# A change to a kernel

A Trainium2 kernel in raw Bass. Each change is traced through the code before it is run; then its result is given, and at the end why.

## The inputs

From the reference program:

~~~python
D_MODEL = 1024
BATCH = 1
SEQ = 512
DEPTH = 1
HEAD_DIM = 64
SWA_Q_HEADS = 8
SWA_KV_HEADS = 2
SWA_WINDOW = 128
FOX_HEADS = 8
BLOCK = 128
ROPE_THETA = 10000.0
N_EXPERTS = 32
TOP_K = 4
D_FF_EXPERT = D_MODEL
SWIGLU_LIMIT = 7.0
SWIGLU_ALPHA = 1.702
EPS = 1e-6
NEG = -1e30
ATTN_SCALE = HEAD_DIM ** -0.5
SWA_Q_W = SWA_Q_HEADS * HEAD_DIM
SWA_KV_W = SWA_KV_HEADS * HEAD_DIM
FOX_W = FOX_HEADS * HEAD_DIM
IN_SPLITS = (SWA_Q_W, SWA_KV_W, SWA_KV_W, FOX_W, FOX_W, FOX_W, FOX_HEADS, 2 * D_MODEL)
IN_W = SWA_Q_W + 2 * SWA_KV_W + 3 * FOX_W + FOX_HEADS + 2 * D_MODEL
kernel_name = "hybrid_swa_sink_fox_moe_block"
_drawn_inputs = setup_inputs
def setup_inputs(seed: int = 0) -> dict:
    key = jax.random.key(seed)
    ks = jax.random.split(key, 24)
    f32 = jnp.float32
    def nrm(k, shape, scale):
        return jax.random.normal(k, shape, f32) * scale
    L = DEPTH
    return {
        "x": nrm(ks[0], (BATCH, SEQ, D_MODEL), 1.0),
        "positions": (jnp.arange(SEQ, dtype=jnp.int32)[None, :]
                      + jax.random.randint(ks[1], (BATCH, 1), 0, 4096, dtype=jnp.int32)),
        "norm1_g": 1.0 + nrm(ks[2], (L, D_MODEL), 0.02),
        "w_in": nrm(ks[3], (L, D_MODEL, IN_W), D_MODEL ** -0.5),
        "b_forget": 3.0 + nrm(ks[4], (L, FOX_HEADS), 0.5),
        "b_gate": nrm(ks[5], (L, 2 * D_MODEL), 0.02),
        "q_norm_swa": 1.0 + nrm(ks[6], (L, HEAD_DIM), 0.02),
        "k_norm_swa": 1.0 + nrm(ks[7], (L, HEAD_DIM), 0.02),
        "sinks": nrm(ks[8], (L, SWA_Q_HEADS), 0.5),
        "q_norm_fox": 1.0 + nrm(ks[9], (L, HEAD_DIM), 0.02),
        "k_norm_fox": 1.0 + nrm(ks[10], (L, HEAD_DIM), 0.02),
        "w_o_swa": nrm(ks[11], (L, SWA_Q_W, D_MODEL), SWA_Q_W ** -0.5),
        "w_o_fox": nrm(ks[12], (L, FOX_W, D_MODEL), FOX_W ** -0.5),
        "w_out": nrm(ks[13], (L, D_MODEL, D_MODEL), D_MODEL ** -0.5),
        "norm2_g": 1.0 + nrm(ks[14], (L, D_MODEL), 0.02),
        "w_router": nrm(ks[15], (L, D_MODEL, N_EXPERTS), D_MODEL ** -0.5),
        "b_router": nrm(ks[16], (L, N_EXPERTS), 0.01),
        "w_gate_up": nrm(ks[17], (L, N_EXPERTS, D_MODEL, 2 * D_FF_EXPERT), D_MODEL ** -0.5),
        "b_gate_up": nrm(ks[18], (L, N_EXPERTS, 2 * D_FF_EXPERT), 0.01),
        "w_down": nrm(ks[19], (L, N_EXPERTS, D_FF_EXPERT, D_MODEL), D_FF_EXPERT ** -0.5),
        "b_down": nrm(ks[20], (L, N_EXPERTS, D_MODEL), 0.01),
    }
def setup_inputs(seed=0):
    import zlib
    import numpy as np
    out = dict(_drawn_inputs(seed))
    spreads = {}
    factors = {'b_gate': 4.408,
     'q_norm_swa': 3.457,
     'k_norm_swa': 3.969,
     'sinks': 31.057,
     'k_norm_fox': 3.563,
     'b_gate_up': 8.0,
     'b_down': 8.0}
    for name, (base, spread) in spreads.items():
        noise = np.random.default_rng([zlib.crc32(name.encode()), seed]).standard_normal(out[name].shape)
        drawn = base * np.exp(spread * noise) if base else spread * noise
        out[name] = __import__('jax').numpy.asarray(drawn.astype(out[name].dtype))
    for name, factor in factors.items():
        out[name] = (out[name] * factor).astype(out[name].dtype)
    return out
~~~

## The kernel

This version passes the check below. Parts that the changes do not touch are left out, as marked.

~~~python
from contextlib import ExitStack
import numpy as np
import concourse.bass as bass
from concourse import mybir
F32 = mybir.dt.float32
F32R = mybir.dt.float32r
BF16 = mybir.dt.bfloat16
I32 = mybir.dt.int32
ALU = mybir.AluOpType
ACT = mybir.ActivationFunctionType
AX = mybir.AxisListType
P = 128
HD = 64
# ... lines 14 to 19 left out
SCALE = HD ** -0.5
GW = 256
GROUP = 32
N_GROUPS = 3
SLOTS = GROUP * N_GROUPS
# ... lines 25 to 29 left out
def bc(ap, axis, n):
    new = ap.unsqueeze(axis)
    shape = list(new.shape)
    shape[axis] = n
    return new.broadcast_to(shape)
def hybrid_block(nc, x, positions, norm1_g, w_in, b_forget, b_gate, q_norm_swa, k_norm_swa, sinks,
                 q_norm_fox, k_norm_fox, w_o_swa, w_o_fox, w_out, norm2_g, w_router, b_router,
                 w_gate_up, b_gate_up, w_down, b_down, out):
    T, D = x.shape[1:]
    NB, KD = T // P, D // P
    HF = b_forget.shape[1]
# ... lines 41 to 45 left out
    E, F = w_gate_up.shape[1], w_down.shape[2]
# ... lines 47 to 62 left out
    ITEMS = 2 * E + 2
    PAIRS = E // 2 - 1
    MAX_PAIRS = PAIRS + -(-MAX_EXTRA // 2)
# ... lines 66 to 70 left out
    with ExitStack() as ctx:
        base = (nc.sbuf_base + 63) // 64 * 64
# ... lines 73 to 82 left out
            def put(self, name, shape, dt=F32):
                size = int(np.prod(shape[1:])) * (2 if dt == BF16 else 4)
                t = nc.alloc_sbuf_tensor_at(name, shape, dt, offset=self.at)
                Region.offset[name] = self.at
                self.at += (size + 31) // 32 * 32
                assert self.at <= self.end, (name, self.at - self.end)
                return t
        def in_place_of(old, name, shape, dt=F32):
            return nc.alloc_sbuf_tensor_at(name, shape, dt, offset=Region.offset[old])
        K = 1024
        stage, hold = Region(48 * K), Region(48 * K)
        xreg, r1, r2, work, const = Region(16 * K), Region(32 * K), Region(36 * K), Region(10 * K), Region(17 * K)
# ... lines 95 to 121 left out
        x_tok = xreg.put("x_tok", [P, NB, D])
# ... lines 123 to 133 left out
        h2T = r1.put("h2T", [P, KD, T])
        h2n = r1.put("h2n", [P, NB, D])
        tok = r2.put("tok", [P, NB, QKV])
        r2.rewind()
# ... lines 138 to 155 stand in the diff
        ang_k = work.put("ang_k", [P, NB, HD // 2])
# ... lines 157 to 167 left out
        lgT = work.put("lgT", [P, T])
        HN = SWA_H + FOX_H
        ident = const.put("ident", [P, P])
        ident_b = const.put("ident_b", [P, P], BF16)
        mask_b = const.put("mask_b", [P, 2, P], BF16)
        upto = const.put("upto", [P, T])
# ... lines 174 to 178 left out
        tok_f = const.put("tok_f", [P, NB])
        minus_b = const.put("minus_b", [P, P], BF16)
        levels = const.put("levels", [P, LEVELS])
        first_place = const.put("first_place", [P, ITEMS])
        low_place = const.put("low_place", [P, ITEMS])
        end_place = const.put("end_place", [P, ITEMS])
        place_of = const.put("place_of", [P, 2])
# ... lines 186 to 197 stand in the diff
        bgu = const.put("bgu", [P, E, 2 * KD])
        eyes = const.put("eyes", [P, E])
        c_rows = const.put("c_rows", [P, T], F32R)
# ... lines 201 to 210 left out
        sink_bc = const.put("sink_bc", [P, HQ])
# ... lines 212 to 217 stand in the diff
        pos_f = const.put("pos_f", [P, NB])
# ... lines 219 to 224 left out
        b_dn = [in_place_of("upto", "b_dn0", [P, D // 2]), in_place_of("c_rows", "b_dn1", [P, D // 2])]
        gateT = in_place_of("hs_sum", "gateT", [P, P])
        lg = in_place_of("mask_b", "lg", [P, NB, E])
        r_gt = in_place_of("iota_i", "r_gt", [P, NB, E])
# ... lines 229 to 243 stand in the diff
        ext_ex = r2.put("ext_ex", [P, E])
# ... lines 245 to 257 left out
        big_col = r2.put("big_col", [E, 1])
# ... lines 259 to 271 stand in the diff
        dn_odd01 = r1.put("dn_odd01", [P, 2, 2 * D])
        gu_tok = r1.put("gu_tok", [P, N_GROUPS, F // 2])
# ... lines 274 to 288 stand in the diff
        w_ob_v = w_o_fox[0].rearrange("(k p) n -> p k n", p=P)
# ... lines 290 to 292 left out
        def sem(name):
            return ctx.enter_context(nc.semaphore(name))
# ... lines 295 to 301 left out
        consts, ident_done, squared = sem("consts"), sem("ident_done"), sem("squared")
# ... lines 303 to 321 left out
        h2_ready, h2_stored = sem("h2_ready"), sem("h2_stored")
        h2T_ps, h2T_out = sem("h2T_ps"), [sem("h2T_out0"), sem("h2T_out1")]
        logits_ps, r_shifted, r_exp, picked = sem("logits_ps"), sem("r_shifted"), sem("r_exp"), sem("picked")
        lgT_ps, lgT_ready = sem("lgT_ps"), sem("lgT_ready")
# ... lines 326 to 332 stand in the diff
        extra_ready, extra_ps_done, tables = sem("extra_ready"), sem("extra_ps_done"), sem("tables")
        row_sum, gates_step = sem("row_sum"), sem("gates_step")
        sel_ready, list_ps, idx_ready, xg_in = sem("sel_ready"), sem("list_ps"), sem("idx_ready"), sem("xg_in")
        xT_ps, xT_ready = sem("xT_ps"), sem("xT_ready")
        gu_used = [sem(f"gu_used{q}") for q in range(KD // 2)]
        bank_done, rows_kept, gu_turned, gu_out = sem("bank_done"), sem("rows_kept"), sem("gu_turned"), sem("gu_out")
# ... lines 339 to 354 stand in the diff
            return gu_head[:, k, :] if k < 6 else gu_tail[:, k - 6, :]
        def dn_chunk(i, j):
            return (dn_odd01[:, j, :] if j < 2 else (dn_odd2, dn_odd3)[j - 2][:, :]) if i % 2 else dn_even[:, j, :]
        def every_second(t):
            return slice(t // 2 * 2 * P + t % 2, (t // 2 + 1) * 2 * P, 2)
# ... lines 360 to 372 left out
        def _(sp):
            for c in range(NB):
                sp.dma_start(x_tok[:, c, :], x_v[:, c, :]).then_inc(x_in[c], 16)
            for g in range(G_END):
                if g >= 2:
                    sp.wait_ge(split_lo, g - 1)
                dst, s = st_w[:, g % 2], stage_in[g % 2]
# ... lines 380 to 422 left out
            sp.wait_ge(split_lo, G_END)
            load_gu(0, 3)
            sp.wait_ge(group_done, G_END)
            for j in range(4):
                load_dn(0, 0, j)
            for c in range(NB):
                sp.wait_ge(h2_ready, c + 1)
# ... lines 430 to 436 stand in the diff
                if q < KD // 2 - 1:
                    sp.wait_ge(gu_used[q], counted(2, i, pair))
                else:
                    sp.wait_ge(bank_done, counted(5, groups_before(i), pair))
# ... lines 441 to 444 left out
            n_pairs = sp.value_load(pairs[0:1, 0:1], min_val=PAIRS, max_val=MAX_PAIRS)
            with sp.Fori(0, n_pairs) as pair:
                for i in (2, 3):
# ... lines 448 to 450 left out
                        load_gu(e, q)
# ... lines 452 to 457 stand in the diff
            def then(ins):
                steps[0] += 1
                ins.then_inc(pool_step, 1)
                pool.wait_ge(pool_step, steps[0])
            g = nc.gpsimd
            then(g.memset(ident[:, :], 0.0))
            then(g.affine_select(out=ident[:, :], in_=ident[:, :], compare_op=ALU.not_equal, fill=1.0,
                                 base=0, pattern=[[-1, P]], channel_multiplier=1))
# ... lines 466 to 479 left out
            g.affine_select(out=upto[:, 0:P], in_=upto[:, 0:P], compare_op=ALU.is_ge, fill=0.0,
                            base=0, pattern=[[1, P]], channel_multiplier=-1)
# ... lines 482 to 485 left out
            g.affine_select(out=mask_b[:, 1, :], in_=mask_b[:, 1, :], compare_op=ALU.is_ge, fill=NEG,
                            base=0, pattern=[[-1, P]], channel_multiplier=1)
            for row in range(0, P, 32):
                then(g.affine_select(out=c_pick[:, :], in_=c_pick[:, :], compare_op=ALU.not_equal, fill=1.0,
                                     base=-row, pattern=[[-1, HF]], channel_multiplier=1))
# ... lines 491 to 508 left out
            for c in range(NB):
# ... lines 510 to 570 stand in the diff
            act.dma_start(vec_rows[0:8, :], norm1_g[0].rearrange("(r c) -> r c", c=P)).then_inc(rows_in, 16)
# ... lines 572 to 588 left out
            for k in range(KD):
                act.wait_ge(hT_ps, k + 1)
                sc.activation(hT_h[:, k, :], ps[:, k % 4, :], ACT.Identity,
                              scale=vcol[:, k:k + 1]).then_inc(hT_hi, 1)
# ... lines 593 to 691 left out
            def keep_rows(i, pair=None):
                if i > 0:
                    act.wait_ge(gu_turned, counted(5, groups_before(i), pair))
                for n in range(groups(i)):
                    act.wait_ge(bank_done, counted(5, groups_before(i) + n + 1, pair))
                    sc.copy(gu_tok[:, n, :], ps[:, n, :]).then_inc(rows_kept, 1)
            def sigmoid(i, pair=None):
                s = slice(0, groups(i) * GROUP)
                act.wait_ge(g_ready, counted(2, i + 1, pair))
                if i > 0:
                    act.wait_ge(gs_ready, counted(2, i, pair))
# ... lines 703 to 732 stand in the diff
            v = nc.vector
            steps = [0]
            def then(ins):
                steps[0] += 1
                ins.then_inc(dve_step, 1)
                dve.wait_ge(dve_step, steps[0])
# ... lines 739 to 763 left out
            dve.wait_ge(consts, 1)
            v.tensor_reduce(eyes[:, :], ident[:, :].rearrange("p (a e) -> p e a", e=E), AX.X, ALU.add)
            row = tok_f[:, 0:1]
# ... lines 767 to 781 stand in the diff
            v.tensor_copy(ekey_row[:, :], iota_f[0:E, 0:E])
            then(v.tensor_copy(ekey_col[:, :], tok_f[0:E, 0:1]))
# ... lines 784 to 939 left out
# ... lines 940 to 948 stand in the diff
            dve.wait_ge(logits_ps, 1)
# ... lines 950 to 979 left out
            def item(i, pair):
                return slice(i, i + 1) if pair is None else bass.ds(pair * 2 + i, 1)
# ... lines 982 to 999 left out
            def then_gates(ins, i, step, pair):
                ins.then_inc(gates_step, 1)
                dve.wait_ge(gates_step, counted(4, 2 * i + step, pair))
            def index(i, pair=None):
# ... lines 1004 to 1021 stand in the diff
                if i > 0:
                    dve.wait_ge(a_ready, counted(2, i, pair))
                for n in range(groups(i)):
                    s = slice(n * GROUP, (n + 1) * GROUP)
                    halves = ps[:, n, :].rearrange("p (a k s) -> p a k s", a=2, s=GROUP)
                    dve.wait_ge(gu_turned, counted(5, groups_before(i) + n + 1, pair))
# ... lines 1028 to 1032 left out
                v.tensor_scalar(act_u[:, :, rows], act_u[:, :, rows], LIMIT, -LIMIT, ALU.min, ALU.max).then_inc(u_ready, 1)
                dve.wait_ge(sig_ready, counted(2, i + 1, pair))
                v.tensor_tensor(act_g[:, :, rows], act_g[:, :, rows], act_s[:, :, rows], ALU.mult).then_inc(gs_ready, 1)
                dve.wait_ge(gs_ready, counted(2, i + 1, pair))
                dve.wait_ge(u_ready, counted(2, i + 1, pair))
                if i > 0:
# ... lines 1039 to 1050 stand in the diff
                    dve.wait_ge(bdn_ps, m + 1)
                    v.tensor_tensor(x_tok[:, c, n0:n0 + 512], x_tok[:, c, n0:n0 + 512], ps[:, 4 + m % 2, :],
                                    ALU.add).then_inc(bdn_out, 1)
# ... lines 1054 to 1071 left out
            then(v.tensor_copy(row_tab[:, :, :, 3], r_ex[:, :, :]))
            v.tensor_tensor(row_tab[:, :, :, 4], r_ex[:, :, :], row_tab[:, :, :, 3], ALU.subtract).then_inc(rows0_ready, 1)
            dve.wait_ge(order_ps, 1)
# ... lines 1075 to 1086 stand in the diff
            then(v.tensor_reduce(ext[:, :], over[:, :, :], AX.X, ALU.add))
            then(v.tensor_tensor_scan(ext_in[:, :], ext[:, :], zeros[:, :], 0.0, ALU.add, ALU.add))
            then(v.tensor_tensor(ext_ex[:, :], ext_in[:, :], ext[:, :], ALU.subtract))
# ... lines 1090 to 1117 left out
            v.tensor_scalar(pairs[:, :], pairs_f[:, :], float(PAIRS), None, ALU.add).then_inc(items_ready, 1)
            dve.wait_ge(items_ready, 1)
            e = dve.value_load(experts[0:1, 2:3], min_val=0, max_val=E - 1)
            pick(2, e)
# ... lines 1122 to 1131 stand in the diff
                for i in (1, 2):
# ... lines 1133 to 1147 stand in the diff
            pe.wait_ge(rows_in, 64)
            pe.transpose(ps[:, 6, 0:32], vec_rows[:, :], ident[0:32, 0:32]).then_inc(rows_ps, 1)
# ... lines 1150 to 1371 left out
            for c in range(NB):
                dst = ps[:, 6, c * E:(c + 1) * E]
# ... lines 1374 to 1383 left out
            def lists(i, pair=None):
                pe.wait_ge(sel_ready, counted(2, i + 1, pair))
                if i > 0:
                    pe.wait_ge(idx_ready, counted(2, i, pair))
                for a in (0,) if i % 2 else (0, 1):
# ... lines 1389 to 1406 stand in the diff
                for m in (2 * c, 2 * c + 1):
                    if m >= 2:
                        pe.wait_ge(bdn_out, m - 1)
                    pe.matmul(ps[:, 4 + m % 2, :], gateT[c * E:(c + 1) * E, :],
                              b_dn[m % 2][c * E:(c + 1) * E, :], start=True, stop=True).then_inc(bdn_ps, 1)
            def gate_up(i, pair=None):
# ... lines 1413 to 1415 left out
                for k in range(KD):
                    if k % 2 == 0:
                        pe.wait_ge(gu_in[k // 2], counted(32, i * 16 + 16, pair))
                    for n in range(groups(i)):
                        for j in range(4):
                            ins = pe.matmul(ps[j * GROUP:(j + 1) * GROUP, n, :], xT[:, k, n * GROUP:(n + 1) * GROUP],
                                            gu_chunk(k)[:, j * 512:(j + 1) * 512], start=(k == 0), stop=(k == KD - 1))
                        if k == KD - 1:
# ... lines 1424 to 1429 stand in the diff
                        bias_rows((k + 1) // 2)
# ... lines 1431 to 1438 left out
            def turn_gate_up(i, pair=None):
                for n in range(groups(i)):
                    pe.wait_ge(rows_kept, counted(5, groups_before(i) + n + 1, pair))
                    out_v = ps[:, n, :].rearrange("p (j c s) -> p c j s", j=4, c=4)
                    for c in range(4):
                        ins = pe.transpose(out_v[:, c], gu_tok[:, n, every_second(c)], ident[:, :])
# ... lines 1445 to 1464 stand in the diff
            pe.wait_ge(sel_ready, 1)
# ... lines 1466 to 1477 left out
            pe.wait_ge(idx_ready, 1)
            for a in (0, 1):
                for c in range(NB):
                    ins = pe.matmul(list_v[:, a, 2:5], sel[:, c, a, :], row_tab[:, c, 0, 2:5], start=(c == 0), stop=(c == NB - 1))
# ... lines 1482 to 1492 stand in the diff
            with pe.Fori(0, n_pairs) as pair:
# ... lines 1494 to 1506 stand in the diff
def kernel(**inputs):
# ... lines 1508 to 1520 left out
~~~

## The check

Each version is built for the chip and then run in the instruction-level simulator with its race detector on. The run must end, and the outputs must be finite and agree with the reference within bounds. A version can fail by a data race, a semaphore race, a deadlock, NaN or inf, wrong values, a read of memory that it has not written, or a refusal by the build. The simulator fills memory that was never written with NaN and refuses most reads of bytes that still belong to an earlier tile. The race detector takes semaphore waits and drains, with what follows from them, as order. Queue order serves between TensorE's matmuls and transposes, except in the row-tile case below; on another engine it does not order a compute instruction's write after an earlier compute instruction's read, whatever the distance. It also counts as data races, when nothing orders them, two engines on one PSUM bank and 32-partition quadrant, reads included; two matmuls from different row tiles of one tiling mode into one bank and quadrant; and two Pool instructions in which different Q7 cores both read or both write the same 16 partitions, the cores being counted from each operand's start partition. A wait on an engine's compute instruction covers its earlier compute instructions. Most reads of SBUF or PSUM bytes last written under another tensor's name are refused, padding included.

## Change 1, to the kernel above

~~~diff
--- before.py
+++ after.py
@@ -138,18 +138,14 @@
         mT_h = r2.put("mT_h", [P, KD, T], F32R)
         mT_l = r2.put("mT_l", [P, KD, T], F32R)
         r2.rewind()
-        xg_a = r2.put("xg_a", [P, D // 2])
-        xg_b = r2.put("xg_b", [HD, D // 2])
+        xg = r2.put("xg", [SLOTS, D])
         xT = r2.put("xT", [P, KD, SLOTS])
         aT = r2.put("aT", [P, KD, SLOTS])
-        y_a = r2.put("y_a", [P, D // 2])
-        y_b = r2.put("y_b", [HD, D // 2])
-        r2.at -= D * 4
-        r2.at += D * 4
-        y_odd = r2.put("y_odd", [HD, D // 2])
+        y_at = r2.at
+        y_hi = [r2.put(f"y_hi{n}", [P, D // 2], F32R) for n in range(3)]
+        y_lo = [r2.put(f"y_lo{n}", [P, D // 2], F32R) for n in range(3)]
+        y_end = r2.at
         sel = r2.put("sel", [P, NB, 2, P], BF16)
-        slot_of = r2.put("slot_of", [P, 2, P])
-        slot_i = r2.put("slot_i", [P, 2, P], I32)
         c_hi = work.put("c_hi", [P, T], F32R)
         lf = work.put("lf", [P, NB, P])
         ang = work.put("ang", [P, NB, HD // 2])
@@ -186,12 +182,10 @@
         limits = const.put("limits", [E, E])
         x_limit = const.put("x_limit", [E, 1])
         above = const.put("above", [P, 3])
-        in_row = const.put("in_row", [P, 1])
         zeros = const.put("zeros", [P, E])
         place_rank = const.put("place_rank", [E, E])
         ekey_row = const.put("ekey_row", [E, E])
         ekey_col = const.put("ekey_col", [E, 1])
-        warm_b = const.put("warm_b", [P, T], BF16)
         inv = const.put("inv", [P, HD // 2])
         vcol = const.put("vcol", [P, 32])
         g2_near = const.put("g2_near", [P, KD])
@@ -212,6 +206,7 @@
         sink_neg = const.put("sink_neg", [P, HQ])
         brt = const.put("brt", [P, E])
         w_rt = const.put("w_rt", [P, KD, E])
+        warm_b = const.put("warm_b", [P, T], BF16)
         g_sw = const.put("g_sw", [P, 2, HD])
         g_fx = const.put("g_fx", [P, 2])
         pos_i = const.put("pos_i", [P, NB], I32)
@@ -229,15 +224,28 @@
         r_eq = in_place_of("g_sw", "r_eq", [P, NB, E])
         r_in = in_place_of("mx", "r_in", [P, NB, E])
         r_ex = in_place_of("den", "r_ex", [P, NB, E])
+        put_even, put_even_b = in_place_of("upto", "put_even", [P, T], F32R), in_place_of("c_rows", "put_even_b", [P, T], F32R)
+        put_odd = in_place_of("w_rt", "put_odd", [P, T], F32R)
+        token_of = in_place_of("lgT", "token_of", [P, T])
+        row_tab = r2.put("row_tab", [P, NB, E, 5], BF16)
+        row_now = r2.put("row_now", [P, NB, 5], BF16)
+        slot_tab = r2.put("slot_tab", [P, NB, E])
+        experts = r2.put("experts", [1, ITEMS], I32)
+        pairs = r2.put("pairs", [1, 1], I32)
+        idx_g = r2.put("idx_g", [SLOTS, 1], I32)
+        row_f = r2.put("row_f", [P, 2])
+        put_row = r2.put("put_row", [P, 3])
+        row_all = r2.put("row_all", [P, ITEMS, 2])
+        slot_of = r2.put("slot_of", [P, 2, P])
+        assert r2.at <= r2.start + 28 * K, r2.at - r2.start
+        r2.at = y_at
         top8 = r2.put("top8", [P, NB, 8])
         need = r2.put("need", [P, NB])
         zsum = r2.put("zsum", [P, NB])
         sel_b = r2.put("sel_b", [P, NB, E], BF16)
         sign_b = r2.put("sign_b", [P, NB, E], BF16)
-        slot_tab = r2.put("slot_tab", [P, NB, E])
-        row_tab = r2.put("row_tab", [P, NB, E, 5], BF16)
-        row_now = r2.put("row_now", [P, NB, 5], BF16)
-        row_f = r2.put("row_f", [P, 2])
+        slot_i = r2.put("slot_i", [P, 2, P], I32)
+        token_i = r2.put("token_i", [P, T], I32)
         cnt = r2.put("cnt", [P, E])
         ext = r2.put("ext", [P, E])
         ext_in = r2.put("ext_in", [P, E])
@@ -259,13 +267,7 @@
         big_row = r2.put("big_row", [P, E])
         past = r2.put("past", [1, E // 2])
         pairs_f = r2.put("pairs_f", [1, 1])
-        experts = r2.put("experts", [1, ITEMS], I32)
-        pairs = r2.put("pairs", [1, 1], I32)
-        idx_g = r2.put("idx_g", [P, 2], I32)
-        idx_s = r2.put("idx_s", [P, 2], I32)
-        idx_all = r2.put("idx_all", [P, ITEMS, 2], I32)
-        gate_all = r2.put("gate_all", [P, ITEMS, 2])
-        assert r2.at <= r2.start + 28 * K
+        assert r2.at <= y_end
         r2.rewind(28 * K)
         dn_odd2 = r2.put("dn_odd2", [P, 2 * D])
         r1.rewind()
@@ -274,15 +276,14 @@
         act_g = r1.put("act_g", [P, KD, SLOTS])
         act_u = r1.put("act_u", [P, KD, SLOTS])
         act_s = r1.put("act_s", [P, KD, SLOTS])
+        gate_all = r1.put("gate_all", [P, ITEMS, 2])
         ps = ctx.enter_context(nc.psum_tensor("ps", [P, 8, 512], F32))
-        xT_a = ps[:, 6, :].rearrange("p (k s) -> p k s", k=KD)
-        xT_b = ps[:, 7, 0:256].rearrange("p (k s) -> p k s", k=KD)
+        xT_a = ps[:, 6, 0:5 * SLOTS].rearrange("p (k s) -> p k s", k=5)
+        xT_b = ps[:, 7, 0:3 * SLOTS].rearrange("p (k s) -> p k s", k=3)
         list_v = ps[:, 3, 0:10].rearrange("p (a n) -> p a n", a=2)
         cnt_col, order_row, big_ps = ps[0:E, 4, 64:65], ps[0:1, 0, 0:E], ps[:, 0, E:2 * E]
         extra_ps = ps[:, 3, 128:128 + 3 * E].rearrange("p (a x) -> p a x", a=3)
         h2_dram = nc.dram_tensor("h2_dram", (T, D), F32, kind="Internal").ap()
-        h2_rows = h2_dram.rearrange("t (h n) -> (t h) n", h=2)
-        out_rows = out[0].rearrange("t (h n) -> (t h) n", h=2)
         x_v = x[0].rearrange("(c p) d -> p c d", p=P)
         w_in_v = w_in[0].rearrange("(k p) n -> p k n", p=P)
         w_oa_v = w_o_swa[0].rearrange("(k p) n -> p k n", p=P)
@@ -326,7 +327,6 @@
         place_ps, gates_ready, gateT_ps, gateT_ready = (sem("place_ps"), sem("gates_ready"), sem("gateT_ps"),
                                                         sem("gateT_ready"))
         bdn_ps, bdn_out = sem("bdn_ps"), sem("bdn_out")
-        acc_set = [sem(f"acc_set{c}") for c in range(NB)]
         items_ready, slots_ready = sem("items_ready"), sem("slots_ready")
         ranked, order_ps, order_ready = sem("ranked"), sem("order_ps"), sem("order_ready")
         cnt_ps, gates0_ps, rows0_ready = sem("cnt_ps"), sem("gates0_ps"), sem("rows0_ready")
@@ -339,16 +339,16 @@
         g_ready, u_ready, sig_ready, gs_ready = sem("g_ready"), sem("u_ready"), sem("sig_ready"), sem("gs_ready")
         a_ready = sem("a_ready")
         dn_used = [sem(f"dn_used{j}") for j in range(4)]
-        y_odd_ready, ya_ready, yb_ready, y_free = sem("y_odd_ready"), sem("ya_ready"), sem("yb_ready"), sem("y_free")
-        idx_s_ready, added, turn = sem("idx_s_ready"), sem("added"), sem("turn")
+        y_high, y_kept, put_ready = sem("y_high"), sem("y_kept"), sem("put_ready")
+        sums_ps, sums_added, y_used, out_done = sem("sums_ps"), sem("sums_added"), sem("y_used"), sem("out_done")
+        row_copied, turn = sem("row_copied"), sem("turn")
+        x_raw, token_ready = sem("x_raw"), sem("token_ready")
         def groups(i):
             return N_GROUPS - i % 2
         def groups_before(i):
             return 3 * i - i // 2
         def lists_before(i):
             return 2 * i - i // 2
-        def bigs_before(i):
-            return i - i // 2
         def counted(per_pair, at, pair):
             return at if pair is None else pair * per_pair + at
         def gu_chunk(k):
@@ -430,7 +430,7 @@
                 sp.dma_start(h2_dram[c * P:(c + 1) * P, :], h2n[:, c, :]).then_inc(h2_stored, 16)
             sp.wait_ge(order_ready, 1)
             e1 = sp.value_load(experts[0:1, 1:2], min_val=0, max_val=E - 1)
-            sp.wait_ge(xg_in, 32)
+            sp.wait_ge(xg_in, 16)
             for j in range(4):
                 load_dn(e1, 1, j)
             def gu_free(q, i, pair=None):
@@ -452,6 +452,10 @@
                     for j in range(4):
                         sp.wait_ge(dn_used[j], counted(2, i - 1, pair))
                         load_dn(e, i, j)
+            for c in range(NB):
+                sp.wait_ge(sums_added, n_pairs * 4 + (c + 6))
+                sp.dma_start(out[0, c * P:(c + 1) * P, :], x_tok[:, c, :]).then_inc(out_done, 16)
+            sp.wait_ge(out_done, 16 * NB)
         @block.gpsimd
         def _(pool):
             steps = [0]
@@ -510,61 +514,60 @@
                 pool.wait_ge(hs_var, c + 1)
                 g.tensor_tensor(hs_r[:, c, :], hs_sum[:, c, :], minus_half[:, c, :], ALU.pow).then_inc(hs_rstd, 1)
             pool.wait_ge(group_done, G_END)
-            g.iota(slot_i[:, 0, :], pattern=[[GROUP, 2], [0, 2], [1, GROUP]], base=0, channel_multiplier=0)
+            g.iota(slot_i[:, 0, :], pattern=[[0, 2], [1, 2 * GROUP]], base=0, channel_multiplier=0)
             then(g.iota(slot_i[:, 1, :], pattern=[[0, 4], [1, GROUP]], base=2 * GROUP, channel_multiplier=0))
             g.tensor_copy(slot_of[:, :, :], slot_i[:, :, :]).then_inc(slots_ready, 1)
             pool.wait_ge(var_ready, 2)
             g.tensor_tensor(rstd[:, 1, :], ssq[:, 1, :], minus_half[:, 0, 0:NB], ALU.pow).then_inc(rstd_ready, 1)
-            def gather(small):
-                g.indirect_dma_start(out=xg_a[:, :], out_offset=None, in_=h2_rows[:, :],
-                                     in_offset=bass.IndirectOffsetOnAxis(ap=idx_g[:, 0:1], axis=0)).then_inc(xg_in, 16)
-                if not small:
-                    g.indirect_dma_start(out=xg_b[:, :], out_offset=None, in_=h2_rows[:, :],
-                                         in_offset=bass.IndirectOffsetOnAxis(ap=idx_g[0:HD, 1:2], axis=0)).then_inc(xg_in, 16)
-            def add_rows(i, pair=None):
-                small = i % 2
-                col = slice(i, i + 1) if pair is None else bass.ds(pair * 2 + i, 1)
-                pool.wait_ge(consts, 1)
-                pool.wait_ge(ya_ready, counted(2, i + 2, pair))
-                if not small:
-                    pool.wait_ge(yb_ready, counted(1, bigs_before(i) + 2, pair))
-                n = 1 if small else 2
-                g.tensor_copy(idx_s[:, 0:n], idx_all[:, col, 0:n].rearrange("p a n -> p (a n)")).then_inc(idx_s_ready, 1)
-                pool.wait_ge(idx_s_ready, counted(2, i + 1, pair))
-                pool.sem_inc(turn, 1)
-                pool.wait_ge(consts, 1)
-                g.indirect_dma_start(out=out_rows[:, :],
-                                     out_offset=bass.IndirectOffsetOnAxis(ap=idx_s[:, 0:1], axis=0),
-                                     in_=y_a[:, :], in_offset=None, compute_op=ALU.add).then_inc(added, 16)
-                if not small:
-                    g.indirect_dma_start(out=out_rows[:, :],
-                                         out_offset=bass.IndirectOffsetOnAxis(ap=idx_s[0:HD, 1:2], axis=0),
-                                         in_=y_b[:, :], in_offset=None, compute_op=ALU.add).then_inc(added, 16)
-                pool.wait_ge(added, counted(48, 16 * lists_before(i + 1), pair))
-                pool.sem_inc(y_free, 1)
-            pool.sem_inc(y_free, 1)
+            pool.wait_ge(logits_ps, 1)
+            then(g.iota(token_i[:, :], pattern=[[1, T]], base=0, channel_multiplier=0))
+            then(g.tensor_copy(token_of[:, :], token_i[:, :]))
+            def gather(i):
+                n = 2 * GROUP if i % 2 else SLOTS
+                g.indirect_dma_start(out=xg[0:n, :], out_offset=None, in_=h2_dram[:, :],
+                                     in_offset=bass.IndirectOffsetOnAxis(ap=idx_g[0:n, 0:1], axis=0)).then_inc(xg_in, 16)
+            def put(table, n):
+                g.tensor_scalar(table[:, :], token_of[:, :], put_row[:, n:n + 1], None, ALU.is_equal).then_inc(put_ready, 1)
             pool.wait_ge(h2_stored, 16 * NB)
             pool.wait_ge(idx_ready, 1)
-            gather(False)
+            gather(0)
             pool.wait_ge(idx_ready, 2)
-            pool.wait_ge(xT_ps, 1)
-            gather(True)
+            pool.wait_ge(x_raw, 1)
+            gather(1)
             pool.wait_ge(idx_ready, 3)
-            pool.wait_ge(xT_ps, 2)
-            gather(False)
-            for c in range(NB):
-                pool.wait_ge(acc_set[c], 16)
+            pool.wait_ge(x_raw, 2)
+            gather(2)
             pool.wait_ge(items_ready, 1)
             n_pairs = pool.value_load(pairs[0:1, 0:1], min_val=PAIRS, max_val=MAX_PAIRS)
+            pool.wait_ge(bdn_ps, 8)
+            g.memset(y_hi[2][:, :].bitcast(F32), 0.0)
+            then(g.memset(y_lo[2][:, :].bitcast(F32), 0.0))
+            g.tensor_copy(put_odd[:, :], y_lo[2][:, :].bitcast(F32)).then_inc(put_ready, 1)
+            then(g.tensor_copy(put_row[:, 1:3], row_all[:, 0, :]))
+            put(put_even, 1)
+            put(put_even_b, 2)
             with pool.Fori(0, n_pairs) as pair:
-                for i in (1, 2):
-                    pool.wait_ge(idx_ready, pair * 2 + (i + 3))
-                    pool.wait_ge(xT_ps, pair * 2 + (i + 2))
-                    pool.sem_inc(turn, 1)
-                    gather(i % 2 == 1)
-                    add_rows(i - 1, pair)
-            add_rows(0, n_pairs)
-            add_rows(1, n_pairs)
+                pool.wait_ge(idx_ready, pair * 2 + 4)
+                pool.wait_ge(x_raw, pair * 2 + 3)
+                pool.sem_inc(turn, 1)
+                gather(1)
+                pool.wait_ge(y_used, pair + 2)
+                g.tensor_copy(put_row[:, 0:1], row_all[:, bass.ds(pair * 2 + 1, 1), 0:1].rearrange("p a n -> p (a n)"))
+                g.tensor_copy(put_row[:, 1:3], row_all[:, bass.ds(pair * 2 + 2, 1), :].rearrange("p a n -> p (a n)")).then_inc(row_copied, 1)
+                pool.wait_ge(row_copied, pair + 1)
+                pool.sem_inc(turn, 1)
+                put(put_odd, 0)
+                put(put_even, 1)
+                put(put_even_b, 2)
+                pool.wait_ge(idx_ready, pair * 2 + 5)
+                pool.wait_ge(x_raw, pair * 2 + 4)
+                pool.sem_inc(turn, 1)
+                gather(2)
+            pool.wait_ge(y_used, n_pairs + 2)
+            g.tensor_copy(put_row[:, 0:1], row_all[:, bass.ds(n_pairs * 2 + 1, 1), 0:1].rearrange("p a n -> p (a n)")).then_inc(row_copied, 1)
+            pool.wait_ge(row_copied, n_pairs + 1)
+            pool.sem_inc(turn, 1)
+            put(put_odd, 0)
         @block.scalar
         def _(act):
             sc = nc.scalar
@@ -703,30 +706,26 @@
                 sc.activation(act_s[:, :, s], act_g[:, :, s], ACT.Sigmoid, scale=ALPHA).then_inc(sig_ready, 1)
             def weigh(i, pair=None):
                 col = slice(i, i + 1) if pair is None else bass.ds(pair * 2 + i, 1)
-                act.wait_ge(consts, 1)
                 act.wait_ge(dn_used[3], counted(2, i + 1, pair))
-                act.wait_ge(y_free, counted(2, i + 1, pair))
-                if i % 2 == 0:
-                    sc.activation(y_odd[:, :], ps[HD:P, 5, :], ACT.Identity,
-                                  scale=gate_all[HD:P, col, 1:2].rearrange("p a n -> p (a n)")).then_inc(y_odd_ready, 1)
-                sc.activation(y_a[:, :], ps[:, 4, :], ACT.Identity,
-                              scale=gate_all[:, col, 0:1].rearrange("p a n -> p (a n)")).then_inc(ya_ready, 1)
-            for c in range(NB):
-                act.wait_ge(bdn_out, 2 * c + 2)
-                act.dma_start(out[0, c * P:(c + 1) * P, :], x_tok[:, c, :]).then_inc(acc_set[c], 16)
+                act.wait_ge(y_used, counted(1, i + 1, pair))
+                for a in (0,) if i % 2 else (0, 1):
+                    ins = sc.activation(y_hi[i % 2 * 2 + a][:, :], ps[:, 4 + a, :], ACT.Identity,
+                                        scale=gate_all[:, col, a:a + 1].rearrange("p a n -> p (a n)"))
+                ins.then_inc(y_high, 1)
             keep_rows(0)
             sigmoid(0)
-            act.sem_inc(ya_ready, 1)
+            act.sem_inc(y_used, 1)
             act.wait_ge(items_ready, 1)
             n_pairs = act.value_load(pairs[0:1, 0:1], min_val=PAIRS, max_val=MAX_PAIRS)
-            keep_rows(1)
-            sigmoid(1)
-            weigh(0)
+            act.wait_ge(put_ready, 1)
             with act.Fori(0, n_pairs) as pair:
-                for i in (2, 3):
+                for i in (1, 2):
                     keep_rows(i, pair)
                     sigmoid(i, pair)
                     weigh(i - 1, pair)
+            weigh(0, n_pairs)
+            keep_rows(1, n_pairs)
+            sigmoid(1, n_pairs)
             weigh(1, n_pairs)
         @block.vector
         def _(dve):
@@ -767,15 +766,13 @@
             for n in range(3):
                 ins = v.tensor_scalar(above[:, n:n + 1], row, float(GROUP * (n + 1)), None, ALU.is_ge)
             then(ins)
-            then(v.tensor_tensor(in_row[:, :], above[:, 0:1], above[:, 1:2], ALU.subtract))
-            then(v.tensor_tensor(in_row[:, :], in_row[:, :], above[:, 2:3], ALU.add))
-            then(v.scalar_tensor_tensor(out=place_of[:, 0:1], in0=in_row[:, :], scalar=-1.0 * GROUP, in1=row,
-                                        op0=ALU.mult, op1=ALU.add))
-            then(v.scalar_tensor_tensor(out=place_of[:, 0:1], in0=above[:, 1:2], scalar=-1.0 * GROUP, in1=place_of[:, 0:1],
-                                        op0=ALU.mult, op1=ALU.add))
-            then(v.scalar_tensor_tensor(out=place_of[:, 1:2], in0=above[:, 1:2], scalar=-1.0 * GROUP, in1=place_of[:, 0:1],
+            then(v.tensor_tensor(place_of[:, 1:2], above[:, 0:1], above[:, 2:3], ALU.add))
+            then(v.tensor_tensor(place_of[:, 1:2], place_of[:, 1:2], above[:, 1:2], ALU.add))
+            then(v.scalar_tensor_tensor(out=place_of[:, 1:2], in0=place_of[:, 1:2], scalar=-1.0 * GROUP, in1=row,
                                         op0=ALU.mult, op1=ALU.add))
             then(v.tensor_scalar(place_of[:, 1:2], place_of[:, 1:2], float(SMALL), None, ALU.add))
+            then(v.scalar_tensor_tensor(out=place_of[:, 0:1], in0=above[:, 1:2], scalar=-2.0 * GROUP, in1=row,
+                                        op0=ALU.mult, op1=ALU.add))
             dve.wait_ge(tables, 1)
             then(v.tensor_tensor(limits[:, :], limits[:, :], eyes[0:E, :], ALU.mult))
             v.tensor_reduce(x_limit[:, :], limits[:, :], AX.X, ALU.add)
@@ -940,9 +937,9 @@
             v.tensor_reduce(ssq[:, 1, :], ssq_g[:, :, :].rearrange("p m c -> p c m"), AX.X, ALU.add).then_inc(x1_sum, 1)
             dve.wait_ge(x1_sum, 1)
             v.tensor_scalar(ssq[:, 1, :], ssq[:, 1, :], 1.0 / D, EPS, ALU.mult, ALU.add).then_inc(var_ready, 1)
-            v.tensor_scalar(row_tab[:, :, :, 0], bc(zeros[:, :], 1, NB), tok_f[:, 0:1], 2.0, ALU.add, ALU.mult)
-            for c in range(NB):
-                v.memset(row_tab[:, c, :, 1], 2.0 * P * c)
+            v.tensor_scalar(row_tab[:, :, :, 0], bc(zeros[:, :], 1, NB), tok_f[:, 0:1], None, ALU.add)
+            for c in range(NB):
+                v.memset(row_tab[:, c, :, 1], 1.0 * P * c)
             dve.wait_ge(lgT_ps, 1)
             v.tensor_copy(lgT[:, :], ps[:, 6, :]).then_inc(lgT_ready, 1)
             dve.wait_ge(rstd_ready, 2)
@@ -1004,18 +1001,31 @@
                 n = 1 if i % 2 else 2
                 dve.wait_ge(list_ps, counted(2, i + 1, pair))
                 if i > 0:
-                    dve.wait_ge(xg_in, counted(48, 16 * lists_before(i), pair))
+                    dve.wait_ge(xg_in, counted(32, 16 * i, pair))
                 v.tensor_reduce(row_f[:, 0:n], list_v[:, 0:n, 0:2], AX.X, ALU.add).then_inc(row_sum, 1)
                 dve.wait_ge(row_sum, counted(2, i + 1, pair))
-                v.tensor_scalar(idx_g[:, 0:n], row_f[:, 0:n], in_row[:, :], None, ALU.add)
-                v.tensor_scalar(idx_all[:, item(i, pair), 0:n].rearrange("p a n -> p (a n)"), row_f[:, 0:n], in_row[:, :], None,
-                                ALU.add).then_inc(idx_ready, 1)
-            def move_rows(i, pair=None):
-                dve.wait_ge(xT_ps, counted(2, i + 1, pair))
-                ins = v.tensor_tensor(xT[:, :, 0:2 * GROUP], xT_a, bc(g2_near[:, :], 2, 2 * GROUP), ALU.mult)
+                v.tensor_copy(idx_g[0:2 * GROUP, :], row_f[0:2 * GROUP, 0:1])
                 if i % 2 == 0:
-                    ins = v.tensor_tensor(xT[:, :, 2 * GROUP:], xT_b, bc(g2_near[:, :], 2, GROUP), ALU.mult)
-                ins.then_inc(xT_ready, 1)
+                    v.tensor_copy(idx_g[2 * GROUP:SLOTS, :], row_f[2 * GROUP:SLOTS, 1:2])
+                v.tensor_copy(row_all[:, item(i, pair), 0:n].rearrange("p a n -> p (a n)"), row_f[:, 0:n]).then_inc(idx_ready, 1)
+            def move_first_rows():
+                dve.wait_ge(x_raw, 1)
+                v.tensor_tensor(xT[:, 0:5, :], xT_a, bc(g2_near[:, 0:5], 2, SLOTS), ALU.mult)
+                v.tensor_tensor(xT[:, 5:KD, :], xT_b, bc(g2_near[:, 5:KD], 2, SLOTS), ALU.mult).then_inc(xT_ready, 1)
+            def turn_rows(i, pair=None):
+                rows = slice(0, groups(i) * GROUP)
+                dve.wait_ge(xg_in, counted(32, 16 * i + 16, pair))
+                dve.wait_ge(bank_done, counted(5, groups_before(i), pair))
+                near = xg[:, :].rearrange("s (k p a) -> s p k a", p=P, a=2)
+                for n in range(groups(i)):
+                    s = slice(n * GROUP, (n + 1) * GROUP)
+                    for q in range(4):
+                        r = slice(q * GROUP, (q + 1) * GROUP)
+                        ins = v.transpose(xT[r, :, s].rearrange("r (k a) s -> r k a s", a=2),
+                                          near[s, r].rearrange("s p k a -> s k a p"))
+                ins.then_inc(x_raw, 1)
+                dve.wait_ge(x_raw, counted(2, i + 1, pair))
+                v.tensor_tensor(xT[:, :, rows], xT[:, :, rows], bc(g2_near[:, :], 2, groups(i) * GROUP), ALU.mult).then_inc(xT_ready, 1)
             def activate(i, e, pair=None):
                 at = bgu[:, e, :] if isinstance(e, int) else bgu[:, bass.ds(e, 1), :].rearrange("p a j -> p (a j)")
                 rows = slice(0, groups(i) * GROUP)
@@ -1039,12 +1049,19 @@
                     dve.wait_ge(dn_used[3], counted(2, i, pair))
                 v.scalar_tensor_tensor(out=aT[:, :, rows], in0=act_u[:, :, rows], scalar=1.0, in1=act_g[:, :, rows],
                                        op0=ALU.add, op1=ALU.mult).then_inc(a_ready, 1)
-            def weigh_odd(i, pair=None):
+            def keep_low(i, pair=None):
                 col = slice(i, i + 1) if pair is None else bass.ds(pair * 2 + i, 1)
-                dve.wait_ge(y_odd_ready, counted(1, bigs_before(i) + 1, pair))
-                v.scalar_tensor_tensor(out=y_b[:, :], in0=ps[0:HD, 5, :],
-                                       scalar=gate_all[0:HD, col, 1:2].rearrange("p a n -> p (a n)"),
-                                       in1=y_odd[:, :], op0=ALU.mult, op1=ALU.add).then_inc(yb_ready, 1)
+                dve.wait_ge(y_high, counted(2, i + 1, pair))
+                for a in (0,) if i % 2 else (0, 1):
+                    n = i % 2 * 2 + a
+                    ins = v.scalar_tensor_tensor(out=y_lo[n][:, :], in0=ps[:, 4 + a, :],
+                                                 scalar=gate_all[:, col, a:a + 1].rearrange("p a n -> p (a n)"),
+                                                 in1=y_hi[n][:, :].bitcast(F32), op0=ALU.mult, op1=ALU.subtract)
+                ins.then_inc(y_kept, 1)
+            def add_sums(c, n):
+                dve.wait_ge(sums_ps, n)
+                v.tensor_tensor(x_tok[:, c, :], x_tok[:, c, :], ps[:, 6:8, :].rearrange("p h n -> p (h n)"),
+                                ALU.add).then_inc(sums_added, 1)
             def add_bias(c):
                 for m in (2 * c, 2 * c + 1):
                     n0 = m % 2 * 512
@@ -1075,12 +1092,13 @@
             v.tensor_copy(experts[:, 0:E], order_row).then_inc(order_ready, 1)
             v.tensor_copy(big_row[:, :], big_ps)
             dve.wait_ge(gates0_ps, 1)
+            dve.wait_ge(h2_stored, 16 * NB)
             keep_gates(0)
             add_bias(0)
             dve.wait_ge(order_ready, 1)
             e = dve.value_load(experts[0:1, 1:2], min_val=0, max_val=E - 1)
             pick(1, e)
-            move_rows(0)
+            move_first_rows()
             then(v.scalar_tensor_tensor(out=cnt[:, :], in0=big_row[:, :], scalar=-1.0 * GROUP, in1=cnt[:, :],
                                         op0=ALU.mult, op1=ALU.add))
             then(v.tensor_tensor(over[:, :, :], bc(cnt[:, :], 2, LEVELS), bc(levels[:, :], 1, E), ALU.is_gt))
@@ -1122,10 +1140,11 @@
             add_bias(2)
             add_bias(3)
             dve.wait_ge(bdn_out, 8)
-            v.memset(need[:, 0:1], 0.0).then_inc(yb_ready, 1)
+            dve.sem_inc(y_kept, 1)
+            dve.sem_inc(sums_added, 1)
             index(2)
             keep_gates(2)
-            move_rows(1)
+            turn_rows(1)
             activate(0, 0)
             n_pairs = dve.value_load(pairs[0:1, 0:1], min_val=PAIRS, max_val=MAX_PAIRS)
             with dve.Fori(0, n_pairs) as pair:
@@ -1133,15 +1152,23 @@
                     e = dve.value_load(experts[0:1, bass.ds(pair * 2 + i, 1)], min_val=0, max_val=E - 1)
                     later = dve.value_load(experts[0:1, bass.ds(pair * 2 + (i + 2), 1)], min_val=0, max_val=E - 1)
                     pick(i + 2, later, pair)
+                    if i == 2:
+                        for c in range(NB):
+                            add_sums(c, pair * 4 + (c + 1))
                     index(i + 2, pair)
                     keep_gates(i + 2, pair)
-                    move_rows(i + 1, pair)
+                    turn_rows(i + 1, pair)
                     activate(i, e, pair)
-                    if i == 1:
-                        weigh_odd(0, pair)
+                    keep_low(i - 1, pair)
+            keep_low(0, n_pairs)
+            for c in range(NB):
+                add_sums(c, n_pairs * 4 + (c + 1))
             e = dve.value_load(experts[0:1, bass.ds(n_pairs * 2 + 1, 1)], min_val=0, max_val=E - 1)
             activate(1, e, n_pairs)
-            weigh_odd(0, n_pairs)
+            keep_low(1, n_pairs)
+            for c in range(NB):
+                dve.wait_ge(sums_added, n_pairs * 4 + (c + 2))
+                add_sums(c, n_pairs * 4 + (c + 5))
         @block.tensor
         def _(pe):
             pe.wait_ge(ident_done, 1)
@@ -1389,18 +1416,30 @@
                     for c in range(NB):
                         ins = pe.matmul(list_v[:, a, :], sel[:, c, a, :], row_now[:, c, :], start=(c == 0), stop=(c == NB - 1))
                 ins.then_inc(list_ps, 1)
-            def turn_rows(i, pair=None):
-                pe.wait_ge(xg_in, counted(48, 16 * lists_before(i + 1), pair))
-                if i > 0:
-                    pe.wait_ge(xT_ready, counted(2, i, pair))
-                by_half_a = ps[:, 6, :].rearrange("p (h c g s) -> p c g h s", h=2, c=4, g=2)
-                by_half_b = ps[:, 7, 0:256].rearrange("p (h c s) -> p c h s", h=2, c=4)
-                for c in range(4):
-                    ins = pe.transpose(by_half_a[:, c], xg_a[:, every_second(c)], ident[:, :])
-                if i % 2 == 0:
-                    for c in range(4):
-                        ins = pe.transpose(by_half_b[:, c], xg_b[:, every_second(c)], ident[0:HD, 0:HD])
-                ins.then_inc(xT_ps, 1)
+            def turn_first_rows():
+                pe.wait_ge(xg_in, 16)
+                for k in range(KD):
+                    dst = xT_a[:, k, :] if k < 5 else xT_b[:, k - 5, :]
+                    ins = pe.transpose(dst, xg[:, every_second(k)], ident[0:SLOTS, 0:SLOTS])
+                ins.then_inc(x_raw, 1)
+            def sums(parts, c, pair, n):
+                pe.wait_ge(sums_added, n)
+                for at, (table, y) in enumerate(parts):
+                    for half in (y_hi[y], y_lo[y]):
+                        for h in (0, 1):
+                            rows = slice(h * HD, (h + 1) * HD)
+                            ins = pe.matmul(ps[:, 6 + h, :], table[rows, c * P:(c + 1) * P], half[rows, :],
+                                            start=(at == 0 and half is y_hi[y]),
+                                            stop=(at == len(parts) - 1 and half is y_lo[y]))
+                return ins
+            def pair_sums(c, pair):
+                if c == 0:
+                    pe.wait_ge(y_kept, pair * 2 + 2)
+                    pe.wait_ge(put_ready, pair * 3 + 3)
+                ins = sums(((put_odd, 2), (put_even, 0), (put_even_b, 1)), c, pair, pair * 4 + (c + 1))
+                ins.then_inc(sums_ps, 1)
+                if c == NB - 1:
+                    pe.sem_inc(y_used, 1)
             def bias_rows(c):
                 pe.wait_ge(gateT_ready, 1)
                 pe.wait_ge(b_dn_in, 2 * 16 * NB)
@@ -1424,6 +1463,8 @@
                             ins.then_inc(bank_done, 1)
                     if k % 2 and k < KD - 1:
                         ins.then_inc(gu_used[k // 2], 1)
+                    if i == 2 and k % 2:
+                        pair_sums(k // 2, pair)
                     if i == 0 and k == 1:
                         lists(1)
                     if i == 0 and k in (2, 4, 5):
@@ -1445,20 +1486,19 @@
                     ins.then_inc(gu_turned, 1)
             def down(i, pair=None):
                 pe.wait_ge(a_ready, counted(2, i + 1, pair))
-                pe.wait_ge(yb_ready, counted(1, bigs_before(i) + 1, pair))
-                pe.wait_ge(ya_ready, counted(2, i + 1, pair))
+                pe.wait_ge(y_kept, counted(2, i + 1, pair))
                 for j in range(4):
                     pe.wait_ge(dn_in[i % 2][j], counted(16, i // 2 * 16 + 16, pair))
                     for k in (0, 1):
                         for u in range(4):
                             ins = pe.matmul(ps[u * GROUP:(u + 1) * GROUP, 4, :],
-                                            aT[:, 2 * j + k, u // 2 * GROUP:(u // 2 + 1) * GROUP],
-                                            dn_chunk(i, j)[:, k * D + u % 2 * 512:k * D + (u % 2 + 1) * 512],
+                                            aT[:, 2 * j + k, u % 2 * GROUP:(u % 2 + 1) * GROUP],
+                                            dn_chunk(i, j)[:, k * D + u // 2 * 512:k * D + (u // 2 + 1) * 512],
                                             start=(j == 0 and k == 0), stop=(j == 3 and k == 1))
                     if i % 2 == 0:
                         for u in range(4):
-                            ins = pe.matmul(ps[u * GROUP:(u + 1) * GROUP, 5, :], aT[:, 2 * j + u // 2, 2 * GROUP:],
-                                            dn_chunk(i, j)[:, u // 2 * D + u % 2 * 512:u // 2 * D + (u % 2 + 1) * 512],
+                            ins = pe.matmul(ps[u * GROUP:(u + 1) * GROUP, 5, :], aT[:, 2 * j + u % 2, 2 * GROUP:],
+                                            dn_chunk(i, j)[:, u % 2 * D + u // 2 * 512:u % 2 * D + (u // 2 + 1) * 512],
                                             start=(j == 0), stop=(j == 3))
                     ins.then_inc(dn_used[j], 1)
             keep_warm(7)
@@ -1482,11 +1522,10 @@
             ins.then_inc(gates0_ps, 1)
             bias_rows(0)
             keep_warm(6)
-            turn_rows(0)
+            turn_first_rows()
             keep_warm(6)
             gate_up(0)
             lists(2)
-            turn_rows(1)
             turn_gate_up(0)
             pe.wait_ge(items_ready, 1)
             n_pairs = pe.value_load(pairs[0:1, 0:1], min_val=PAIRS, max_val=MAX_PAIRS)
@@ -1494,13 +1533,18 @@
                 for i in (1, 2):
                     gate_up(i, pair)
                     lists(i + 2, pair)
-                    turn_rows(i + 1, pair)
                     turn_gate_up(i, pair)
                     down(i - 1, pair)
+            down(0, n_pairs)
             gate_up(1, n_pairs)
+            for c in range(NB):
+                pair_sums(c, n_pairs)
             turn_gate_up(1, n_pairs)
-            down(0, n_pairs)
             down(1, n_pairs)
+            pe.wait_ge(y_kept, n_pairs * 2 + 3)
+            pe.wait_ge(put_ready, n_pairs * 3 + 4)
+            for c in range(NB):
+                sums(((put_odd, 2),), c, n_pairs, n_pairs * 4 + (c + 5)).then_inc(sums_ps, 1)
 _INS = ["x", "positions", "norm1_g", "w_in", "b_forget", "b_gate", "q_norm_swa", "k_norm_swa", "sinks",
         "q_norm_fox", "k_norm_fox", "w_o_swa", "w_o_fox", "w_out", "norm2_g", "w_router", "b_router",
         "w_gate_up", "b_gate_up", "w_down", "b_down"]
~~~

### Trace

1. The hunks in order.
 - r2 layout: `xg` [96,1024] replaces `xg_a`/`xg_b`. Six F32R `y_hi`/`y_lo` tiles replace `y_a`/`y_b`/`y_odd`. `slot_of` moves and `slot_i` joins scratch laid over y.
 - const: `in_row` goes and `warm_b` moves behind `w_rt`.
 - In place: `put_even`, `put_even_b`, `put_odd` and `token_of`.
 - r1 gains `gate_all`. PSUM views: `xT_a` is 5x96 in bank 6, `xT_b` 3x96 in bank 7.
 - Semaphores: `y_high`, `y_kept`, `put_ready`, `sums_ps`, `sums_added`, `y_used`, `out_done`, `row_copied`, `x_raw`.
 - SP stores the output at the end. Pool gathers whole rows and builds 0/1 tables. ACT writes `y_hi`. DVE writes `y_lo`, turns rows and adds sums. PE scatters through matmuls into banks 6 and 7.

2. Space. r2: 4096+3072+3072+12288+2048 = 24576. Then 1280+64+512+288+32+32+32+32+544+1024 = 3840, so 28416 <= 28672. Scratch: the old assert left at most 8192 bytes after the fixed tiles. Of these 3360 were tables now elsewhere, so at most 4832 remain. With `slot_i` 1024 and `token_i` 2048 that is 7904 <= 12288. r1: 16384+6144+9216+544 = 32288 <= 32768. All fit.

3. Does `put_odd` (2048 bytes) overrun `w_rt` (1024)? The next tile is now `warm_b`, 1024 bytes, so it covers exactly both. Their PE readers precede the bias matmuls, and `pool.wait_ge(bdn_ps, 8)` stands before the write. The same wait ends the reads of `b_dn0`/`b_dn1` under `put_even` and `put_even_b`. `token_of` over `lgT` follows `logits_ps`, incremented after PE read `lgT`.

4. `gate_all` now lies on the tail of `h2n`. The added `dve.wait_ge(h2_stored, 16 * NB)` precedes `keep_gates(0)`, and `gates0_ps` covers earlier PE work. That closes the store's read.

5. Mapping. `place_of[:,0]` is p - 64*(p>=64), and `slot_of[:,0]` repeats 0..63 twice. Column 1 is 64 + p%32. `down` puts slots (u%2)*32 and half u//2 on partitions 32u, so partition p holds slot p%64 and half p//64. Bank 5 holds even and odd k in the two 32-row halves of each 64, and both carry the same token, so the sum completes. `row_tab` holds p and 128c, exact in bf16, and `idx_g` is the token row. The values agree.

6. Row turning. `near` has d = 256k+2p+a, and chunk 2k+a is what `every_second` selects. Each 32x32 block of `v.transpose` lands at the right partitions. Overwriting xT waits for `bank_done` 3 at i=1 and 5 at i=2, the ends of `gate_up(0)` and `gate_up(1)`. The in-place multiply waits for `x_raw`. `gather` waits for `x_raw` before overwriting `xg`. Operands are single-source SBUF; the Trainium skill names DVE transposes as 32x32 blocks.

7. Gather counts: 16 each, three in the prologue, 32 per pair. `index(3,0)` needs 48, given by `gather(2)`; `index(4,0)` needs 64, given by the loop's `gather(1)`, issued before the `y_used` wait. No cycle there.

8. y buffers. `down(0)` needs `y_kept` 1, the `dve.sem_inc` after `bdn_out` 8. `down(1)` needs 2, from `keep_low(0)`. `weigh(1,p)` writes `y_hi[2]` after `dn_used[3]` 2p+2, and PE issued `pair_sums(p)` before `down(1,p)`. `weigh(0,p+1)` follows `down(0,p+1)` likewise. So ACT never depends on `y_used` alone.

9. Unwritten reads: the first `pair_sums` reads `y_hi[2]`, `y_lo[2]` and `put_odd`. Pool zeroes all three before `put_ready` 1, and PE waits for 3. ACT waits for `put_ready` 1 before its loop. Scratch under y was used before `items_ready`, on the printed lines; the bodies of `pick` and `keep_gates` are left out.

10. Sums. PE needs `sums_added` 4p+c+1, with 1 from the seed. DVE adds after `sums_ps` 4p+c+1. In the tail `pair_sums(c,n)` gives 4n+5, the odd remainder needs 4n+c+5, DVE first waits 4n+c+2, and SP stores at 4n+c+6. Half h always writes bank 6+h, so the two 64-row tiles never share a bank. The x_tok read-after-write is ordered through PE's wait.

11. Deadlock at pair 0, i=2: DVE does `pick(4)`, then waits for `sums_ps` 1. PE in `gate_up(2)` needs `y_kept` 2, already given by `keep_low(0)`, and `put_ready` 3. Then `lists(4)`, `index(4)`, `turn_rows(3)` and `gather(2)` follow. At the end ACT does `weigh(0,n)` before `keep_rows(1,n)`, matching PE's `down(0,n)` before `gate_up(1,n)`. It runs through.

12. Tables. Pool rewrites `put_odd` after `pool.wait_ge(y_used, pair + 2)`, and that increment is a bare `pe.sem_inc(y_used, 1)` behind the c=3 matmuls. The Trainium skill's PSUM page warns that an increment on a sequencer-only instruction is no completion signal. Are the c=3 reads of columns 384..511 covered otherwise? c=0..2 are, through `sums_added`; c=3 is not, since Pool has no later PE wait there. Under the check's rule a wait on an engine's compute instruction covers its earlier compute instructions, which orders these reads if `sem_inc` counts as a PE instruction. The exposure on the chip stays.

13. `put_row` is rewritten on Pool after its own reads. `y_used` comes after PE's wait for `put_ready` 3p+3, so the earlier table builds have ended. `row_copied` orders the new reads. `put_ready` goes 1, 3, then +3 per pair, and 3n+4 last: consistent.

14. F32R legality: tables and y tiles are written in F32R by ACT, DVE and Pool, except two zero memsets through `bitcast(F32)`. Zero is exact either way. The high and low split keeps precision.

15. Weighing: space, counts, mapping and first writes close. The riskiest new access is Pool's rewrite of `put_odd` against the c=3 matmuls, closed only by the PE-queued `y_used` increment under the check's covering rule. A data race there is the main alternative; a build refusal of the F32R memset or the transpose pattern is next. The forecast is a pass with moderate confidence.

Verdict before the run: it passes the check (chance of passing: 62 in 100).

### Result

The version failed with a data race.

~~~text
RaceCondition: Single-core race (core 0)
WRITE(put_odd_168) without proper synchronization with prior op READ(put_odd_168) which is PE instruction #2627, but this WRITE is only synchronized with PE instructions through #2600.
Prior Instruction I-5787 :  PE Matmult out=[dt.float32@ps_set+3072:[[4096, 128], [1, 512]]] in=[dt.float32r@y_lo2_89_set:[[512, 64], [1, 512]], dt.float32r@put_odd_168_set+384:[[512, 64], [1, 128]]] start_tensor_calc=False stop_tensor_calc=False tile_size=(64, 128) tile_position=(0, 0) 
Current Instruction I-767 :  PL TensorScalarPtr out=[dt.float32r@put_odd_168_set:[[512, 128], [1, 512]]] in=[dt.float32@token_of_169_set:[[512, 128], [1, 512]], dt.float32@put_row_177_set:[[3, 128], [1, 1]]] op0=AluOpType.is_equal reverse0=False op1=AluOpType.bypass reverse1=False apply_transpose=False is_tensor_scalar_addr=False is_scalar_tensor_tensor=False is_tensor_tensor_scan=False negate_second_output=False  update:S[put_ready]++1
~~~

## Trying a fix

Step 12 found this fault. Pool's `put_odd` rewrite waits only on `y_used`, which the check orders through PE #2600; #2627, a c=3 read at `put_odd` +384, stays open. Pool must wait for the c=3 matmul's own `sums_ps`, in the loop and in the tail alike.

~~~diff
--- before.py
+++ after.py
@@ -552,5 +552,5 @@
                 pool.sem_inc(turn, 1)
                 gather(1)
-                pool.wait_ge(y_used, pair + 2)
+                pool.wait_ge(sums_ps, pair * 4 + 4)
                 g.tensor_copy(put_row[:, 0:1], row_all[:, bass.ds(pair * 2 + 1, 1), 0:1].rearrange("p a n -> p (a n)"))
                 g.tensor_copy(put_row[:, 1:3], row_all[:, bass.ds(pair * 2 + 2, 1), :].rearrange("p a n -> p (a n)")).then_inc(row_copied, 1)
@@ -564,5 +564,5 @@
                 pool.sem_inc(turn, 1)
                 gather(2)
-            pool.wait_ge(y_used, n_pairs + 2)
+            pool.wait_ge(sums_ps, n_pairs * 4 + 4)
             g.tensor_copy(put_row[:, 0:1], row_all[:, bass.ds(n_pairs * 2 + 1, 1), 0:1].rearrange("p a n -> p (a n)")).then_inc(row_copied, 1)
             pool.wait_ge(row_copied, n_pairs + 1)
~~~

Each `pair_sums` group adds four to `sums_ps`, the fourth on its last matmul, so the waits cover every read of the three tables. The next increment needs a later `put_ready`, so no count races and no cycle appears. ACT's y writes stay ordered by `dn_used[3]`. The main risk is a second fault hidden by the first, in the left-out parts or the tail, which keeps the chance well short of certain. Chance of passing: 77 in 100.

The patched version passed the check.

The run confirms that waiting on `sums_ps` in both places cures the race; neither place was run alone, and the patched version was not run on a chip. "Waits only on `y_used`" is too narrow: the loop also passes `idx_ready`, `x_raw` and `row_copied`, none of which covers that read. No overlap of the change is given up beyond the wait for completion. ACT's `y_used` wait still hears the bare increment and is redundant beside `dn_used[3]`.

## Why change 1 failed

The deciding rule, on the Trainium skill's PSUM page: a sequencer-only instruction follows dispatch, not completion, so a bare `pe.sem_inc` vouches only for what PE had waited for or drained. A chip is exposed too, though neither version was run on one. Before the change there were no `put_odd`, `put_even` and `put_even_b` tables, and the y tiles were freed by `pool.sem_inc(y_free, 1)`, equally bare but sound, because `pool.wait_ge(added, ...)` stood before it.

The trace in hindsight. Step 12 found the exact place and then closed it for the check. It cited the warning, noted that c=3 alone was uncovered, and went on: "a wait on an engine's compute instruction covers its earlier compute instructions, which orders these reads if `sem_inc` counts as a PE instruction". That "if" was never tested. A standalone `sem_inc` is the sequencer-only kind that the warning excludes. The neighbouring line `ins.then_inc(sums_ps, 1)` shows the attached form, so the contrast was printed.

Step 15 repeats the error in "closed only by the PE-queued `y_used` increment", although it rightly names the access as the riskiest.

Step 8 holds: `dn_used[3]`, attached to a matmul, covers ACT's rewrites, and the patched version passes with ACT's `y_used` waits left as they were. The recounts in steps 2 and 7 come out the same. Step 15 leaves a doubt over the F32R memset and the transpose pattern; the patched version leaves those lines untouched and passes.

Step 3 is loose where it says that the PE readers precede the bias matmuls. Two `keep_warm(6)` calls stand after `bias_rows(0)`, so if `keep_warm` reads `warm_b`, as its name suggests (its body is left out), they precede only the later ones. The overlay is then safe because Pool waits for all eight.

To carry over. When a buffer's reuse is gated by a new semaphore, check whether the increment is attached to the last reading instruction or to a later instruction that the same engine executes, as `dn_used[3]` is, or whether a wait for the reads or an explicit drain stands before it. A bare `sem_inc` behind matmuls vouches only for what that queue had already waited for or drained.
